# Two-layer transformer: retention, differential and memory attention, SwiGLU

A Trainium2 kernel in Tile, and a series of changes to it. Each change is traced through the code, then its result is given.

The kernel keeps activations feature-major as eight `xT` tiles of 128 by 512 and forms near-fp32 products by splitting matmul operands into a high and a low float32r part, which `mm3` multiplies in three matmuls. Python generators, one per evacuation, norm or attention unit, are interleaved with the matmul stream by `Weave`, which models the clock of each engine and thereby fixes the order in which instructions are issued. Tiles come from tagged pools; `take` and `give` count `wk`, `qk`, `zo`, `tab`, `ps` and `acc` pages against `CAP`, and the framework adds the semaphores and hands a tile its slot at its first write. The feed-forward part runs in four sub-blocks of `SUBS`: the first with direct products and `swiglu`, the others with block products on token halves whose combinations `token_halves` prepares in `tb`. The down projections of one sub-block fill the gaps of the next.

## The inputs

The reference program's inputs, by name, type and shape:

~~~text
x: float32 [1, 512, 1024]
mem: float32 [1, 256, 1024]
attn_norm_w: float32 [2, 1024]
w_in: float32 [2, 1024, 2560]
w_out: float32 [2, 1024, 1024]
mem_norm_w: float32 [1024]
w_mem_kv: float32 [2, 1024, 512]
mem_q_norm_w: float32 [2, 64]
mem_k_norm_w: float32 [2, 64]
ret_gn_w: float32 [1, 6, 128]
diff_q_norm_w: float32 [1, 64]
diff_k_norm_w: float32 [1, 64]
diff_lambda_q1: float32 [1, 64]
diff_lambda_k1: float32 [1, 64]
diff_lambda_q2: float32 [1, 64]
diff_lambda_k2: float32 [1, 64]
diff_subln_w: float32 [1, 128]
ffn_norm_w: float32 [2, 1024]
w_gate_up: float32 [2, 1024, 5632]
w_down: float32 [2, 2816, 1024]
~~~

## The kernel

This version passes the check below. Parts that the changes do not touch are left out, as marked.

~~~python
import heapq
import math
from contextlib import ExitStack
import numpy as np
import concourse.bass as bass
import concourse.tile as tile
from concourse import mybir
from concourse._compat import with_exitstack
from concourse.masks import make_identity
F32 = mybir.dt.float32
F32R = mybir.dt.float32r
AF = mybir.ActivationFunctionType
ALU = mybir.AluOpType
AX = mybir.AxisListType
P = 128
D = 1024
T = 512
M = 256
KT = D // P
TT = T // P
DEPTH = 2
H = 6
HM = 4
DH = 64
MAIN = 768
FFN = 2816
NF = FFN // P
EPS = 1e-6
LAM_INIT = 0.8 - 0.6 * math.exp(-0.3)
HALF = (slice(0, 64), slice(64, 128))
SUBS = ((0, 3), (3, 10), (10, 15), (15, 22))
HT = T // 2
KH = KT // 2
CW = 1024
C_ATT, C_FFN, C_MEM = 0, 16, 32
C_MQ, C_MK, C_GN, C_DQ, C_DK, C_SUB, C_LAM = 40, 42, 44, 50, 51, 52, 53
NPAR = C_LAM + 4 * DH
def in_blocks(layer):
    r = lambda a, n: list(range(a, a + n))
    if layer == 0:
        out = [("v1", r(1280, 256) + r(2304, 256)), ("v0", r(768, 512))]
        for p in range(3):
            out += [(f"q{p}", r(p * P, P)), (f"k{p}", r(384 + p * P, P))]
        out += [(f"g{h}", r(1536 + h * P, P)) for h in range(H)]
    else:
        q0, q1, q2 = [(f"qk{p}", r(p * 256, 256) + r(768 + p * 256, 256)) for p in range(3)]
        v0, v1, qc = ("v0", r(1536, 512)), ("v1", r(2048, 256)), ("qc", r(2304, 256))
        out = [qc, v0, q0, q1, q2, v1]
    return out
KV_AT = (2, 0)
def chunk_specs():
    specs = []
    r = lambda a, n: list(range(a, a + n))
    for l in range(DEPTH):
        for j, (name, cols) in enumerate(in_blocks(l)):
            if j == KV_AT[l]:
                for i in range(4):
                    specs.append((("kv", l, i), "w_mem_kv", l, i * 256, 2, r(0, 512)))
            n = len(cols) // P
            for i in range(n):
                specs.append((("in", l, name, i), "w_in", l, i * (D // n), KT // n, cols))
        for d in range(KT):
            specs.append((("out", l, d), "w_out", l, 0, KT, r(d * P, P)))
        for s, (f0, f1) in enumerate(SUBS):
            for f in range(f0, f1):
                for u in range(2):
                    if s == 0:
                        specs.append((("gu", l, f, u), "w_gate_up", l, 0, KT, r(u * FFN + f * P, P)))
                    else:
                        both = r(f * P, P) + r(FFN + f * P, P)
                        specs.append((("st", l, f, u), "w_gate_up", l, u * KH * P, KH, both))
    for l in range(DEPTH):
        for s, (f0, f1) in enumerate(SUBS):
            for d in range(KT):
                for z, (a, b) in enumerate(pieces(s)):
                    specs.append((("down", l, s, d, z), "w_down", l, (f0 + a) * P, b - a, r(d * P, P)))
    return specs
def pieces(s):
    n = SUBS[s][1] - SUBS[s][0]
    return (0, (n + 1) // 2), ((n + 1) // 2, n)
def gaps(s):
    n = 3 * (SUBS[s][1] - SUBS[s][0])
    places = [[] for _ in range(n + 1)]
    for i, z in enumerate((d, z) for d in range(KT) for z in range(2)):
        places[1 + i * n // (2 * KT)].append(z)
    return places
def y_tag(s, i):
    return "qk" if s % 2 else "zo" if i < 3 else "tab" if s and i == 3 else "qk"
SPECS = chunk_specs()
INDEX = {s[0]: i for i, s in enumerate(SPECS)}
RING = INDEX["down", 0, 0, 0, 0]
NOUT = 4
DELAY = {("pe", "act"): 0.20, ("pe", "dve"): 0.20, ("act", "pe"): 0.23, ("act", "dve"): 0.14,
         ("act", "pool"): 0.17, ("dve", "pe"): 0.20, ("dve", "act"): 0.13, ("dve", "pool"): 0.16,
         ("dve", "dve"): 0.12, ("pool", "pe"): 0.20, ("pool", "dve"): 0.06, ("pool", "act"): 0.08}
EARLY = 0.1
BACKLOG = 4.0
LATER = 4.0
TURNS = ("wr", "wh", "wl")
def region(ap):
    step = ap.ap[0][0]
    lo = ap.offset % step
    return ap.tensor.name, lo, lo + 1 + sum(s * (n - 1) for s, n in ap.ap[1:])
def free_size(ap):
    n = 1
    for d in ap.shape[1:]:
        n *= d
    return n
class Weave:
    def __init__(self):
        self.n, self.q = 0, []
        self.clock = {"pe": 0.0, "dve": 0.0, "act": 0.0, "pool": 0.0, "dma": 0.0}
        self.written = {}
        self.slots, self.slot, self.seen = {}, {}, {}
        self.port = {"dve": [], "pool": []}
        self.rows = 128
        self.last = self.cur = self.now = 0.0
    @property
    def t(self):
        return self.clock["pe"]
    def ready(self, *aps):
        return max([end + DELAY.get((by, "pe"), 2.0) for ap in aps for _, _, end, by in self.written[region(ap)[0]]])
    def add(self, gen, delay=0.2):
        heapq.heappush(self.q, (max(self.now, self.t) + delay, self.n, gen))
        self.n += 1
    def page(self, tag, bufs, name):
        slots = self.slots.setdefault(tag, [[0.0, "pe"] for _ in range(bufs)])
        self.slot[name] = old = slots[0] if tag in TURNS else min(slots)
        slots.append(slots.pop(0))
        self.written[name] = [(0, 1 << 20, *old)]
    def run(self, engine, us, outs, ins, port=False):
        start = self.clock[engine]
        banks = [self.seen.setdefault(region(ap)[0], {}) for ap in ins + outs if ap.tensor.name.startswith("ps_")]
# ... lines 134 to 160 left out
        self.cur = max(self.cur, end + 0.2)
    def backlog(self):
        return max(self.clock["dve"], self.clock["act"]) - max(self.now, self.t)
    def step(self):
        due, _, gen = heapq.heappop(self.q)
        self.now = max(self.now, self.t, due - EARLY)
        self.cur = 0.0
        try:
            delay = next(gen)
        except StopIteration:
            return
        due = max(self.now, self.cur) if delay is None else self.now + max(delay, EARLY + 0.1)
        heapq.heappush(self.q, (due, self.n, gen))
        self.n += 1
    def pump(self):
        self.now = self.t
        while self.q and self.q[0][0] <= self.t + EARLY:
            self.step()
    def until(self, cond):
        self.now = self.t
        for _ in range(100000):
            if cond():
                return
            self.step()
        raise RuntimeError("the side streams wait for each other")
class Engine:
    def __init__(self, weave, name, engine):
        self.weave, self.name, self.engine = weave, name, engine
    def __getattr__(self, op):
        call = getattr(self.engine, op)
        def go(out, *args, **kw):
            named = [v for k, v in kw.items() if isinstance(v, bass.AP) and k != "accum_out"]
            ins = [v for v in args if isinstance(v, bass.AP)] + named
            outs = [out] + [v for k, v in kw.items() if k == "accum_out"]
            n = free_size(ins[0] if op == "tensor_reduce" else out)
            if self.name == "pe":
                us = max(0.108, n / 2400 * (1 if op == "transpose" or kw["rhs"].dtype == F32R else 4) + 0.0134)
                if ins[0].shape[0] == 64:
                    us = 0.11 + 0.00012 * n
                us += 0.19 * (ins[0].shape[0] != self.weave.rows)
                self.weave.rows = ins[0].shape[0]
            elif self.name == "act":
                us = 0.09 + 0.00084 * n + 0.19 * ("accum_out" in kw) + 0.05 * isinstance(kw.get("scale"), bass.AP)
            elif self.name == "pool":
                us = 0.3 + 0.165 * n if kw.get("op") == ALU.pow else 0.17 + 0.0021 * n
            elif self.name == "dma":
                us = n * P * 4 / 360e3
            else:
                us = 0.07 + 0.00104 * n + 0.06 * any(free_size(v) == 1 and n > 1 for v in ins[1:])
            if self.name == "dma":
                self.weave.clock["dma"] = max(self.weave.clock["dma"], self.weave.t, self.weave.now)
            wide = [v for v in ins if free_size(v) > 1 or n == 1]
            here = [not v.tensor.name.startswith("ps_") for v in wide]
            double = sum(here) > 1 or op == "tensor_scalar" and all(here)
            port = self.name == "pool" or self.name == "dve" and double
# ... lines 216 to 219 left out
def body(ctx: ExitStack, tc: tile.TileContext, x_d, mem_d, w_d, par_d, dec_d, ali_d, out_d):
    nc = tc.nc
    const = ctx.enter_context(tc.tile_pool(name="const", bufs=1))
    sb = ctx.enter_context(tc.tile_pool(name="sb", bufs=1))
    ps = ctx.enter_context(tc.tile_pool(name="ps", bufs=1, space=bass.MemoryType.PSUM))
    W = Weave()
    V, A, G = Engine(W, "dve", nc.vector), Engine(W, "act", nc.scalar), Engine(W, "pool", nc.gpsimd)
    TE, DMA = Engine(W, "pe", nc.tensor), Engine(W, "dma", nc.sync)
    uid = [0]
    def nm(s):
        uid[0] += 1
        return f"{s}_{uid[0]}"
    def page(tag, shape, bufs, dt=F32):
        z = sb.tile(shape, dt, tag=tag, name=nm(tag), bufs=bufs)
        W.page(tag, bufs, region(z[:, 0:1])[0])
        return z
    CAP = {"wk": 13, "qk": 16, "zo": 6, "tab": 3, "ps": 8, "acc": 6, "o": 2}
    free = dict(CAP)
    banks = [0.0] * CAP["ps"]
    def need(tag, n, also=None):
        W.until(lambda: free[tag] >= n and (also is None or free[also] >= n))
        for z in (tag, also) if also else (tag,):
            free[z] -= n
    def take(**tags):
        n = tags.get("ps", 0)
        while True:
            if any(free[tag] < n_ for tag, n_ in tags.items()):
                yield 0.3
                continue
            due = max(heapq.nsmallest(n, banks), default=0.0) + 0.2
            if not n or due <= max(W.now, W.t) + EARLY:
                break
            W.cur = due
            yield
        for tag, n in tags.items():
            free[tag] -= n
    def give(tag, n):
        free[tag] += n
        if tag == "ps":
            for _ in range(n):
                heapq.heappush(banks, W.last)
    def wk(shape, dt=F32):
        return page("wk", shape, CAP["wk"], dt)
    def qk(shape, dt=F32R):
        return page("qk", shape, CAP["qk"], dt)
    def zo(shape, dt=F32):
        return page("zo", shape, CAP["zo"], dt)
    def tab(shape):
        return page("tab", shape, 3)
    def y_page(s, i):
        tag = y_tag(s, i)
        return page(tag, [P, T], CAP[tag], F32R)
    def small(n):
        return page("sm", [P, n], 32)
    def bank():
        b = ps.tile([P, 512], F32, tag="ps", name=nm("ps"), bufs=CAP["ps"])
        W.written[region(b[:, :])[0]] = [(0, 512, heapq.heappop(banks), "dve")]
        return b
    def acc():
        need("ps", 1, "acc")
        return bank()
    def f(ap):
        return ap.bitcast(F32)
    ident = const.tile([P, P], F32, name="ident")
    make_identity(nc, ident)
    ones_r = const.tile([P, P], F32R, name="ones")
    ones = f(ones_r)
    nc.vector.memset(ones, 1.0)
    mhalf = const.tile([P, 16], F32, name="mhalf")
    nc.vector.memset(mhalf, -0.5)
    mv = const.tile([P, 2, HM, 2, DH], F32R, name="mv")
    mkY = [const.tile([P, 2, M], F32R, name=f"mkY{c}") for c in range(2)]
    mkL = [const.tile([P, 2, M], F32R, name=f"mkL{c}") for c in range(2)]
    xT = [const.tile([P, T], F32, name=f"xT{k}") for k in range(KT)]
    par = const.tile([P, NPAR], F32, name="par")
    der = const.tile([P, 8], F32, name="der")
    def col(c):
        return par[:, c:c + 1]
    class Store(dict):
        def at(self, k):
            W.until(lambda: k in self)
            return self[k]
    def mm3(out, a, b, start, stop, weave=False, resume=False):
        (aH, aL), (bH, bL) = a, b
        for i, (l_, r_) in enumerate(((aH, bH), (aH, bL), (aL, bH))):
            TE.matmul(out, lhsT=l_, rhs=r_, start=start and i == 0, stop=stop and i == 2, skip_group_check=resume)
            if weave:
                W.pump()
    def mm3_pair(pair):
        for i, (l, r) in enumerate(((0, 0), (0, 1), (1, 0))):
            for out, a, b in pair:
                TE.matmul(out, lhsT=a[l], rhs=b[r], start=i == 0, stop=i == 2)
    def mm_stacked(outs, x, y, yl, xs, ys):
        for c, out in enumerate(outs):
            TE.matmul(out, lhsT=xs(x[c]), rhs=ys(y[c]), start=True, stop=False)
        for c, out in enumerate(outs):
            TE.matmul(out, lhsT=xs(x[c]), rhs=ys(yl[c]), start=False, stop=True)
    def transpose(out, src):
        TE.transpose(out, src, ident)
    def split_h(dH, src, scale=None):
        if scale is None:
            A.activation(dH, src, AF.Copy)
        else:
            A.activation(dH, src, AF.Copy, scale=scale)
    def split_l(dH, dL, src, scale=None):
        if scale is None:
            V.tensor_tensor(dL, src, f(dH), op=ALU.subtract)
        else:
            V.scalar_tensor_tensor(dL, src, scale, f(dH), op0=ALU.mult, op1=ALU.subtract)
    def split(*parts):
        for dH, _, *src in parts:
            split_h(dH, *src)
        yield
        for p in parts:
            split_l(*p)
    def stack(x, src, scale=None):
        rows = [(h, src[h]) if scale is None else (h, src[h], scale[h]) for h in HALF]
        for c, (h, *z) in enumerate(rows):
            split_h(x[c][h], *z)
        yield
        for c, (h, *z) in enumerate(rows):
            split_l(x[c][h], x[c][HALF[1 - c]], *z)
    def twice(y, yl, src, scale=None):
        rows = [(h, src[h]) if scale is None else (h, src[h], scale[h]) for h in HALF]
        for c, (h, *z) in enumerate(rows):
            for o in HALF:
                split_h(y[c][o], *z)
        yield
        for c, (h, *z) in enumerate(rows):
            for o in HALF:
                split_l(y[c][h], yl[c][o], *z)
    def power(dst, src, n):
        G.tensor_tensor(dst, src, mhalf[:, :n], op=ALU.pow)
    loaded, staged = {}, Store()
    def load_chunk(i):
        if i in loaded or i >= RING:
            return
        n = SPECS[i][4] * len(SPECS[i][5])
        raw = page("wr", [P, CW], 3)
        parts = 2 if i < 4 else 1
        cuts = [slice(j * n // parts, (j + 1) * n // parts) for j in range(parts)]
        for s in cuts:
            DMA.dma_start(raw[:, s], w_d[i][:, s])
            if i == 0:
                DMA.dma_start(xT[cuts.index(s)], x_d[cuts.index(s)])
        loaded[i] = raw, cuts, n
    begun, left = set(), set()
    def begin(i):
        if i not in begun and i < RING and SPECS[i][0][0] != "st":
            begun.add(i)
            if i < 3:
                load_chunk(i)
            W.add(split_chunk(i))
    def split_chunk(i):
# ... lines 374 to 399 left out
        load_chunk(i + 3)
    def chunk(*key, ahead=2):
        i = INDEX[key]
        for j in range(ahead + 1 if i > 2 else 2):
            begin(i + j)
        return staged.at(i)
    def xw_page():
        return page("xw", [P, T], 2 * KT, F32R)
    class Norm:
        pass
    def token_norm(srcs, ntok, out, bc=False, sq_sum=None, after=lambda: None):
        n = ntok // P
        if sq_sum is None:
# ... lines 413 to 463 left out
    class NormX:
        def __init__(self, c, bc=False, later=0.0):
            self.c, self.bc, self.xw, self.nrm, self.sums, self.later = c, bc, Store(), Norm(), 0, later
        def add(self, k):
            W.add(self.tile(k))
        def tile(self, k):
# ... lines 470 to 472 left out
            yield from split((h_, l_, xT[k], col(self.c + k)))
            self.xw[k] = h_, l_
            while k > 0 and self.sums == 0:
                yield 0.3
            if self.later:
                yield self.later
            yield from take(tab=1)
            sq = tab([P, T])
            A.activation(sq, xT[k], AF.Square)
            if k == 0:
                self.sq_sum = sq
            else:
                yield
                (V if self.later else G).tensor_tensor(self.sq_sum, self.sq_sum, sq, op=ALU.add)
                give("tab", 1)
            self.sums += 1
            if self.sums == KT:
                W.add(token_norm(None, T, self.nrm, self.bc, self.sq_sum), 0.0)
    def tok_block(layer, name, xw, evac, first=False):
        accs = []
        for i in range(4):
            wH, wL = chunk("in", layer, name, i)
            order = [(t, kk) for t in range(TT) for kk in range(2)]
            for t, kk in sorted(order, key=lambda z: z[1]) if first and i < 3 else order:
                if i == 0 and kk == 0:
                    accs.append(acc())
                k, ts = 2 * i + kk, slice(t * P, (t + 1) * P)
                xH, xL = xw.at(k)
                mm3(accs[t], (xH[:, ts], xL[:, ts]), (wH[kk], wL[kk]), k == 0, k == KT - 1, True)
                if k == KT - 1:
                    W.add(evac(t, accs[t]))
    def tok_block_half(layer, name, xw, evac):
        ws = [chunk("in", layer, name, i, ahead=2 - i) for i in range(2)]
        for t in range(TT):
            a = acc()
            ts = slice(t * P, (t + 1) * P)
            for k in range(KT):
                w = ws[k // 4]
                xH, xL = xw.at(k)
                mm3(a[:, :256], (xH[:, ts], xL[:, ts]), (w[0][k % 4], w[1][k % 4]), k == 0, k == KT - 1, True)
            W.add(evac(t, a[:, :256]))
    def feat_tile(a, w, acts, first=True, last=True, cols=slice(0, T)):
        for i, (k, store, key) in enumerate(acts):
            act = [z[:, cols] for z in store.at(key)]
            mm3(a[:, cols], (w[0][k], w[1][k]), act, first and i == 0, last and i == len(acts) - 1, True)
    def every(store, n):
        return [(k, store, k) for k in range(n)]
    def group_norm(src, em, groups, dst):
        by = lambda z: z.rearrange("p (g d) -> p g d", d=DH)
        ms, mt, q = small(groups), small(groups), small(groups)
        V.tensor_reduce(ms, by(dst), axis=AX.X, op=ALU.add)
        yield
        A.activation(mt, ms, AF.Identity, scale=1.0 / DH, bias=em)
        yield
        power(q, mt, groups)
        yield
        V.tensor_tensor(by(dst), by(src), q.unsqueeze(2).to_broadcast([P, groups, DH]), op=ALU.mult)
    def head_norm(z, po, em):
        A.activation(z, po.rearrange("p (t e) -> p t e", t=TT), AF.Square)
        yield
        ms, mt, q = small(TT), small(TT), small(TT)
        V.tensor_reduce(ms, z, axis=AX.X, op=ALU.add)
        V.scalar_tensor_tensor(mt, ms, 1.0 / P, em, op0=ALU.mult, op1=ALU.add)
        yield
        power(q, mt, TT)
        yield
        V.tensor_tensor(z, po.rearrange("p (t e) -> p t e", t=TT), q.unsqueeze(2).to_broadcast([P, TT, P]), op=ALU.mult)
# ... lines 540 to 551 left out
        def prepare(kp):
            W.cur = W.ready(flat[kp])
            yield
            ks = (2 * kp, 2 * kp + 1)
            parts = [(hs[k // n][:, k % n, :], ls[k // n][:, k % n, :]) for k in ks]
            yield from split(*((*p, srcs[k], col(C_MEM + k)) for p, k in zip(parts, ks)))
            wm.update(zip(ks, parts))
# ... lines 559 to 562 left out
    def mem_kv(layer, mem, mem_norm):
# ... lines 564 to 576 left out
        W.add(mem_side(layer, accs, flat, mem_norm))
    def mem_side(layer, accs, flat, nrm):
        parts = []
        for m in range(2):
# ... lines 581 to 629 left out
    def qc_pages():
        return page("qc", [P, 2, T], 2, F32R), page("qc", [P, 2, T], 2, F32R), []
    def mem_attention(layer, qcs, mem_norm, opage, done, pages):
        def score(st, hp, tp):
            yield from take(ps=2)
# ... lines 635 to 715 left out
    def transpose_head(z):
        tb = bank()
        for t in range(TT):
            transpose(tb[:, t * P:(t + 1) * P], z[:, t, :])
        return tb
    def retention_layer(layer, first, mem_norm):
        xw, nrm = first.xw, first.nrm
        vt = [(page("v", [P, MAIN], 8, F32R), page("v", [P, MAIN], 8, F32R)) for _ in range(TT)]
# ... lines 724 to 726 left out
        def evac_v1(t, a):
            yield from take(wk=1)
            qn = wk([P, 256])
            vH, vL = vt[t][0][:, 512:], vt[t][1][:, 512:]
            split_h(vH, a[:, :256])
            A.activation(qn, a[:, 256:512], AF.Square)
            yield
            split_l(vH, vL, a[:, :256])
            vready.add((1, t))
            yield from qc_evac(layer, t, a[:, 256:512], nrm, qcs, qn)
        def evac_v0(t, a):
            yield from split((vt[t][0][:, :512], vt[t][1][:, :512], a))
            vready.add((0, t))
            give("ps", 1)
            give("acc", 1)
# ... lines 742 to 750 left out
        W.add(free_norm(nrm, gate), 40.0)
        def evac_qk(name, a, res):
            n = 4 if name[0] == "q" else 2
            while free["qk"] < n + 5:
                yield 0.3
            yield from take(qk=n)
            pairs.add(name)
            z = [qk([P, T]) for _ in range(n)]
            yield from twice(z[:2], z[2:], a) if n == 4 else stack(z, a)
            give("ps", 1)
            give("acc", 1)
            res[name[0]] = z
        def qk_proj(p):
            res = {}
            for c in "qk":
                a = acc()
                feat_tile(a, chunk("in", layer, f"{c}{p}", 0), every(xw, KT))
                W.add(evac_qk(f"{c}{p}", a, res))
            return res
        def score(t, h, res, dec, place, got):
            c = h % 2
            n = T - t * P
# ... lines 773 to 787 left out
            got[1] += 1
        def attend(h, res):
            yield from take(tab=1, qk=5)
            dec = tab([P, T])
# ... lines 792 to 848 left out
        def out_pages():
            while free["qk"] < (2 if started[0] == H else 7 if "k2" in pairs else 13):
                yield 0.5
            yield from take(qk=2)
        def lane(p, res):
            while len(res) < 2:
                yield 0.5
            for h in (2 * p, 2 * p + 1):
                while started[0] < h or W.backlog() > BACKLOG:
                    yield 0.5
                W.add(attend(h, res))
                yield 1.0
# ... lines 861 to 881 left out
    def diff_layer(layer, xw, nrm, mem_norm):
# ... lines 883 to 886 left out
        def evac_v(i, t, a):
            while not hasattr(nrm, "r"):
                yield 0.5
            cols = slice(0, 512) if i == 0 else slice(512, MAIN)
            yield from split((vt[t][0][:, cols], vt[t][1][:, cols], a, nrm.r[:, t:t + 1]))
            give("ps", 1)
            give("acc", 1)
            vready[i].add(t)
        def evac_qk(res, t, a, ready):
            while not hasattr(nrm, "r"):
                yield 0.5
            yield from take(wk=1)
            n_ = wk([P, 512])
            A.activation(n_, a, AF.Square)
            yield
            yield from group_norm(a, nrm.em[:, t:t + 1], 8, n_)
            give("ps", 1)
            give("acc", 1)
            if t == 0:
                yield from take(qk=8)
                res.extend((qk([P, T]), qk([P, T])) for _ in range(4))
            while not res:
                yield 0.3
            yield
            yield from take(ps=1)
            pt = bank()
            for i in range(4):
                transpose(pt[:, i * P:(i + 1) * P], n_[:, i * P:(i + 1) * P])
            ts = slice(t * P, (t + 1) * P)
            yield
            yield from split(*((res[i][0][:, ts], res[i][1][:, ts], pt[:, i * P:(i + 1) * P],
                                      dqn if i < 2 else col(C_DK)) for i in range(4)))
            give("wk", 1)
            give("ps", 1)
            ready.append(t)
        def qk_proj(p):
            res, ready = [], []
            tok_block(layer, f"qk{p}", xw, lambda t, a: evac_qk(res, t, a, ready))
            W.add(lane(p, res, ready))
        def unit(h, group, qT, kT, st):
            a, g = group[-1], len(group)
            u = a // 2
            es = slice(h * P, (h + 1) * P)
            pages = st["pages"][u]
            cols = {b: slice(b * P, b * P + (b + 1) * P) if u == 0 else slice(0, (b + 1) * P) for b in group}
            pr = {b: [pages[c if u == 0 else 2 * (b - 2) + c][:, cols[b]] for c in range(2)] for b in group}
            mn, s1, rho = small(2 * g), small(2 * g), small(g)
            yield from take(ps=2)
            scs = [bank(), bank()]
            for b in group:
                st["p"][b] = pr[b][0]
                ts, keys, pair = slice(b * P, (b + 1) * P), slice(0, (b + 1) * P), []
                for c in range(2):
                    rows = slice(c * DH, (c + 1) * DH)
                    pair.append((scs[c][:, cols[b]], [z[rows, ts] for z in qT], [z[rows, keys] for z in kT]))
                mm3_pair(pair)
            if a == TT - 1:
                give("qk", 4)
            yield
            ends = []
            for i, b in enumerate(group):
                for c in range(2):
                    V.tensor_tensor_reduce(pr[b][c], scs[c][:, cols[b]], st["ali"][:, T - (b + 1) * P:], scale=1.0, scalar=3.0e38,
                                           op0=ALU.add, op1=ALU.min, accum_out=mn[:, 2 * i + c:2 * i + c + 1])
                    ends.append(W.last + 0.13)
            give("ps", 2)
            if a == TT - 1:
                give("tab", 1)
            for i, b in enumerate(group):
                for c in range(2):
                    W.cur = ends[2 * i + c]
                    yield
                    dst = st["s0"][:, b:b + 1] if c == 0 else s1[:, i:i + 1]
                    A.activation(pr[b][c], pr[b][c], AF.Exp, bias=mn[:, 2 * i + c:2 * i + c + 1], scale=-1.0, accum_out=dst)
            st["started"] = a + 1
            yield
            V.reciprocal(s1[:, g:2 * g], s1[:, :g])
            V.scalar_tensor_tensor(rho, st["s0"][:, group[0]:a + 1], lam, s1[:, g:2 * g], op0=ALU.mult, op1=ALU.mult)
            for i, b in enumerate(group):
                V.scalar_tensor_tensor(pr[b][0], pr[b][1], rho[:, i:i + 1], pr[b][0], op0=ALU.mult, op1=ALU.add)
            st["done"].update(group)
            if a % 2 == 0:
                return
            yield
            while a - 1 not in st["done"]:
                yield 0.3
            yield from take(ps=u + 1)
            parts = []
            for i in range(u + 1):
                pt = bank()
                w = 0
                for b in (2 * i, 2 * i + 1):
# ... lines 979 to 1037 left out
        def lane(p, res, ready):
            while not ready or len(lanes) < p:
                yield 0.3
            alis = []
            for i in range(2):
                yield from take(tab=1)
                alis.append(tab([P, T]))
                DMA.dma_start(alis[i], ali_d[2 * p + i])
            W.cur = W.ready(alis[0])
            yield
            for i in range(2):
                st = {"ali": alis[i], "s0": page("s0", [P, TT], 6), "av": 0, "started": 0, "p": {}, "done": set(),
                      "pages": [[], []]}
                for group in ((0, 1), (2,), (3,)):
                    a = group[-1]
                    pages = (2, 4, 0)[a - 1]
                    while free["wk"] < pages or st["started"] < group[0] or a not in ready or W.backlog() > BACKLOG:
                        yield 0.3
                    yield from take(wk=pages)
                    st["pages"][a // 2] += [wk([P, T]) for _ in range(pages)]
                    W.add(unit(2 * p + i, group, res[i], res[2 + i], st))
                    yield 0.5
            lanes.append(p)
        W.add(mem_attention(layer, qcs, mem_norm, lambda: zo([P, T], F32R), om, lambda: take(zo=2)))
        for name, _ in in_blocks(layer):
            if name == "v0":
                tok_block(layer, name, xw, lambda t, a: evac_v(0, t, a))
            elif name == "v1":
                tok_block_half(layer, name, xw, lambda t, a: evac_v(1, t, a))
            elif name == "qc":
                tok_block_half(layer, name, xw, lambda t, a: qc_evac(layer, t, a, nrm, qcs))
            else:
                qk_proj(int(name[2]))
        projected.append(True)
        return oT, om
    def add_x(d, a, cols=slice(0, T)):
        V.tensor_tensor(xT[d][:, cols], a[:, cols], xT[d][:, cols], op=ALU.add)
        give("ps", 1)
        give("acc", 1)
    def out_proj(layer, oT, om, early, norm):
        late = [(h, oT, h) for h in range(H) if h not in early]
        early = [(h, oT, h) for h in early] + [(H + i, om, i) for i in range(2)]
# ... lines 1080 to 1103 left out
    def swiglu(accs, nrm, key, ys, eng):
        while not hasattr(nrm, "bc"):
            yield 0.5
        yield from take(wk=2)
        gu = [wk([P, T]), wk([P, T])]
        for u in range(2):
            V.tensor_tensor(gu[u], accs[u], nrm.bc, op=ALU.mult)
            if u == 0:
                half = W.last
            give("ps", 1)
            give("acc", 1)
        W.cur = half + 0.13
        yield
        A.activation(gu[0], gu[0], AF.Silu)
        yield
        eng.tensor_tensor(gu[1], gu[0], gu[1], op=ALU.mult)
        yield
        yH, yL = y_page(0, key), y_page(0, key)
        yield from split((yH, yL, gu[1]))
        give("wk", 2)
        ys[key] = yH, yL
    def token_halves(layer, norm, tb):
        room = []
        for tag, n, bufs in (("v", 3, 8), ("qc", KH, 2)):
            for z in [page(tag, [P, n, HT], bufs, F32R) for _ in range(bufs)]:
                room += [z[:, i, :] for i in range(n)]
        a, b = slice(0, HT), slice(HT, T)
        def sums(j):
            while KH + j not in norm.xw:
                yield 0.5
            x1, x2 = xT[j], xT[KH + j]
            w1, w2 = col(norm.c + j), col(norm.c + KH + j)
            yield from take(wk=3)
            z = [w[:, s] for w in [wk([P, T]) for _ in range(3)] for s in (a, b)]
            A.activation(z[1], x1[:, b], AF.Copy, scale=w1)
            V.tensor_tensor(z[0], x1[:, a], x1[:, b], op=ALU.subtract)
            yield
            V.scalar_tensor_tensor(z[2], x2[:, b], w2, z[1], op0=ALU.mult, op1=ALU.subtract)
            V.scalar_tensor_tensor(z[3], x1[:, a], w1, z[2], op0=ALU.mult, op1=ALU.add)
            V.scalar_tensor_tensor(z[4], x2[:, a], w2, z[3], op0=ALU.mult, op1=ALU.subtract)
            parts = [(room.pop(), room.pop(), *src) for src in ((z[0], w1), (z[2],), (z[3], -1.0), (z[4], -1.0))]
            yield
            for part in parts:
                yield from split(part)
            give("wk", 3)
            tb[j] = [part[:2] for part in parts]
        for j in range(KH):
            W.add(sums(j), 0.0)
            yield 3.0
    def weight_ops(layer, order, ops, live):
        count, raws, sums = 0, {}, {}
        def pieces_in():
            for key in order:
                if key[0] == "down":
                    while len(raws) >= 3:
                        yield 0.3
                    yield from take(wk=1)
                    i = INDEX[key]
                    n = SPECS[i][4] * P
                    raws[key] = wk([P, T])[:, :n]
                    DMA.dma_start(raws[key], w_d[i][:, :n])
        W.add(pieces_in())
        def one(key, dH, dL, src, done):
            W.cur = max(W.ready(src), W.ready(dH) - 0.2)
            yield
            split_h(dH, src)
            yield
            split_l(dH, dL, src)
            n = dH.shape[1] // P
            ops[key] = [[z[:, k * P:(k + 1) * P] for k in range(n)] for z in (dH, dL)]
            done()
        def last(n, then):
            left_ = [n]
            def used():
                left_[0] -= 1
                if left_[0] == 0:
                    then()
            return used
        for key in order:
# ... lines 1183 to 1185 left out
            if key[0] == "down":
                while key not in raws:
                    yield 0.3
                src = raws[key]
                def done(key=key):
                    del raws[key]
                    give("wk", 1)
# ... lines 1193 to 1235 left out
    def gate_up_pair(layer, fk, norm, tb, ops, live, key, ys, fill):
        nrm = norm.nrm
        lo, hi = slice(0, HT), slice(HT, T)
        need("wk", 2)
        part = [wk([P, T]), wk([P, T])]
        st = {}
        def product(name, b, a, first, last):
            w = ops.at(("st", layer, fk, name))
            for j in range(KH):
                act = [z[:, HT * (b - 21):HT * (b - 20)] for z in norm.xw.at(KH + j)] if b in (21, 22) else \
                    [z[:, lo] for z in norm.xw.at(j)] if b == 11 else tb.at(j)[b]
                mm3(a[:, lo], (w[0][j], w[1][j]), act, first and j == 0, last and j == KH - 1, True, not first)
            live[0] -= 1
        def gate():
            while "z" not in st:
                yield 0.3
            yield from take(wk=1)
            g = st["g"] = wk([P, T])
            V.tensor_tensor(g[:, hi], st["z"][:, lo], part[0][:, hi], op=ALU.add)
            give("ps", 1)
            give("acc", 1)
            yield
            while "y" not in st:
                yield 0.2
            W.cur = W.ready(st["y"])
            yield
            V.tensor_tensor(g[:, lo], st["y"][:, lo], part[0][:, lo], op=ALU.add)
            give("ps", 1)
            give("acc", 1)
            give("wk", 1)
            V.tensor_tensor(g, g, nrm.bc, op=ALU.mult)
            yield
            A.activation(g, g, AF.Silu)
            st["gate"] = True
        def up():
            yield from take(wk=1)
            u = wk([P, T])
            V.scalar_tensor_tensor(u[:, lo], x[:, lo], -1.0, nrm.bc[:, lo], op0=ALU.mult, op1=ALU.mult)
            give("ps", 1)
            give("acc", 1)
            V.tensor_tensor(part[1][:, hi], part[1][:, lo], part[1][:, hi], op=ALU.add)
            V.scalar_tensor_tensor(u[:, hi], part[1][:, hi], -1.0, nrm.bc[:, hi], op0=ALU.mult, op1=ALU.mult)
            give("wk", 1)
            while "gate" not in st:
                yield 0.2
            yield
            V.tensor_tensor(u, st["g"], u, op=ALU.mult)
            yield
            yH, yL = y_page(*key), y_page(*key)
            yield from split((yH, yL, u))
            give("wk", 2)
            ys[key[1]] = yH, yL
        x = acc()
        product("a11", 11, x, True, True)
        A.activation(part[0][:, lo], x[:, lo], AF.Copy)
        z = acc()
        product("s1", 0, z, True, True)
        A.activation(part[1][:, hi], z[:, lo], AF.Copy)
        fill()
        product("s2", 2, x, False, True)
        A.activation(part[0][:, hi], x[:, lo], AF.Copy)
        product("s4", 22, z, False, True)
# ... lines 1298 to 1308 left out
    def ffn(layer, norm, finished):
        names = ("a11", "s1", None, "s2", "s4", None, "s3", "a12", None, "a22")
        order = []
        for s in range(1, len(SUBS) + 1):
            if s < len(SUBS):
                places = iter(gaps(s))
                for fk in range(*SUBS[s]):
                    for n_ in names:
                        order += [("st", layer, fk, n_)] if n_ else [("down", layer, s - 1, *p) for p in next(places)]
                order += [("down", layer, s - 1, *p) for p in next(places)]
            else:
                order += [("down", layer, s - 1, d, z) for d in range(KT) for z in range(2)]
        ops, live, tb, ys = Store(), [2], Store(), [Store() for _ in SUBS]
        W.add(token_halves(layer, norm, tb), 1.0)
        for i in range(*SUBS[0]):
            accs = [acc(), acc()]
            for u in range(2):
                w = chunk("gu", layer, i, u)
                if i == SUBS[0][1] - 1 and u == 1:
                    W.add(weight_ops(layer, order, ops, live), 0.0)
                feat_tile(accs[u], w, every(norm.xw, KT))
            W.add(swiglu(accs, norm.nrm, i, ys[0], V))
        live[0] -= 2
        downs = {}
        def down(s, d, z):
            if z == 0:
                downs[d] = acc()
            a, b = pieces(s)[z]
            w = ops.at(("down", layer, s, d, z))
            feat_tile(downs[d], w, [(k - a, ys[s], k) for k in range(a, b)], z == 0, z == 1)
            live[0] -= 1
            if z == 1:
                add_x(d, downs[d])
        for s in range(1, len(SUBS)):
            places = iter(gaps(s))
            def fill():
                for p in next(places):
                    down(s - 1, *p)
# ... lines 1347 to 1385 left out
    def lambda_():
        yield from take(wk=1)
        prod, lsum, lexp = wk([P, 2 * DH]), small(2), small(2)
        lv = par[:, C_LAM:].rearrange("p (a b d) -> p a b d", a=2, b=2)
        V.tensor_tensor(prod.rearrange("p (a d) -> p a d", a=2), lv[:, :, 0, :], lv[:, :, 1, :], op=ALU.mult)
        V.tensor_reduce(lsum, prod.rearrange("p (a d) -> p a d", a=2), axis=AX.X, op=ALU.add)
        give("wk", 1)
        yield
        A.activation(lexp, lsum, AF.Exp)
        yield
        V.tensor_tensor(der[:, 2:3], lexp[:, 1:2], lexp[:, 0:1], op=ALU.subtract)
        V.tensor_scalar(der[:, 2:3], der[:, 2:3], -LAM_INIT, None, op0=ALU.add)
# ... lines 1398 to 1404 left out
    def between(d):
        norms[2].add(d)
        if d == 0:
            mem.extend(mem_load(1))
# ... lines 1409 to 1426 left out
def lay_out(inp):
# ... lines 1428 to 1438 left out
    for l in range(DEPTH):
        par[:, C_ATT + 8 * l:C_ATT + 8 * l + 8] = inp["attn_norm_w"][l].reshape(KT, P).T
        par[:, C_FFN + 8 * l:C_FFN + 8 * l + 8] = inp["ffn_norm_w"][l].reshape(KT, P).T
        par[:, C_MQ + l] = np.tile(inp["mem_q_norm_w"][l], 2)
        par[:, C_MK + l] = np.tile(inp["mem_k_norm_w"][l], 2)
    par[:, C_MEM:C_MEM + 8] = inp["mem_norm_w"].reshape(KT, P).T
    par[:, C_GN:C_GN + H] = inp["ret_gn_w"][0].T
    par[:, C_DQ] = np.tile(inp["diff_q_norm_w"][0], 2)
    par[:, C_DK] = np.tile(inp["diff_k_norm_w"][0], 2)
# ... lines 1448 to 1451 left out
def kernel(**inputs):
# ... lines 1453 to 1458 left out
    aps = [nc.dram_tensor(k, a.shape, F32, kind="ExternalInput").ap() for k, a in arrays.items()]
    out = nc.dram_tensor("out_t", (KT, P, T), F32, kind="ExternalOutput").ap()
# ... lines 1461 to 1466 left out
~~~

## The check

Each version is built for the chip and then run in the instruction-level simulator with its race detector on. The run must end, and the outputs must be finite and agree with the reference within bounds. A version can fail by a data race (a PSUM bank conflict among them), a semaphore race, a deadlock, NaN or inf, wrong values, a read of memory that it has not written, or a refusal by the build. The simulator fills memory that was never written with NaN and refuses most reads of bytes that still belong to an earlier tile. Tile gives a tile its slot at its first write; tiles of one tag take their slots in the order in which the code first writes them, while other ready work may be reordered; a deadlock over slots is found when the kernel is built.

## Change 1, to the kernel above

~~~diff
--- before.py
+++ after.py
@@ -197,8 +197,6 @@
                 us = max(0.108, n / 2400 * (1 if op == "transpose" or kw["rhs"].dtype == F32R else 4) + 0.0134)
                 if ins[0].shape[0] == 64:
                     us = 0.11 + 0.00012 * n
-                us += 0.19 * (ins[0].shape[0] != self.weave.rows)
-                self.weave.rows = ins[0].shape[0]
             elif self.name == "act":
                 us = 0.09 + 0.00084 * n + 0.19 * ("accum_out" in kw) + 0.05 * isinstance(kw.get("scale"), bass.AP)
             elif self.name == "pool":
@@ -483,7 +481,7 @@
                 self.sq_sum = sq
             else:
                 yield
-                (V if self.later else G).tensor_tensor(self.sq_sum, self.sq_sum, sq, op=ALU.add)
+                G.tensor_tensor(self.sq_sum, self.sq_sum, sq, op=ALU.add)
                 give("tab", 1)
             self.sums += 1
             if self.sums == KT:
~~~

The change drops the row-switch cost from the `Weave` estimate of tensor-engine time and puts every `sq_sum` addition of `NormX.tile` on GpSimd. Two things are to be checked: whether the emission order that follows from the new `pe` clock leaves each tile of a tag a slot at its first write, and whether each `sq` page stays intact until the GpSimd addition has read it.

`take` yields while `free[tag] < n_` for any tag asked for and lowers `free` before a stream calls `page`; `give` raises it after the stream has issued its last read. The `pe` clock decides when a stream is stepped and enters none of these counts. `CAP` holds 13 `wk`, 16 `qk`, 6 `zo`, 3 `tab` and 8 `ps`, the `bufs` of those tags. `y_page` is uncounted, but adjacent sub-blocks need 14 + 2 = 16 `qk`. Under the new order a first write therefore waits only for readers issued before it.

`A.activation(sq, xT[k], AF.Square)` writes `sq` and the GpSimd addition reads it before `give("tab", 1)`. That call only lets another stream issue a page; the slot returns after every accessor of `sq`. Both operands are `tab` pages in SBUF, which GpSimd can read. `while k > 0 and self.sums == 0:` keeps all seven additions behind tile 0's square. They are elementwise, so each core rereads only its own 16 partitions of `sq_sum`.

Verdict: it passes the check.

Result: the version passed the check.

## Change 2, on top of change 1

~~~diff
--- before.py
+++ after.py
@@ -113,7 +113,6 @@
         self.written = {}
         self.slots, self.slot, self.seen = {}, {}, {}
         self.port = {"dve": [], "pool": []}
-        self.rows = 128
         self.last = self.cur = self.now = 0.0
     @property
     def t(self):
@@ -921,48 +920,46 @@
             res, ready = [], []
             tok_block(layer, f"qk{p}", xw, lambda t, a: evac_qk(res, t, a, ready))
             W.add(lane(p, res, ready))
-        def unit(h, group, qT, kT, st):
-            a, g = group[-1], len(group)
+        def unit(h, a, qT, kT, st):
+            n = (a + 1) * P
             u = a // 2
+            ts = slice(a * P, (a + 1) * P)
             es = slice(h * P, (h + 1) * P)
             pages = st["pages"][u]
-            cols = {b: slice(b * P, b * P + (b + 1) * P) if u == 0 else slice(0, (b + 1) * P) for b in group}
-            pr = {b: [pages[c if u == 0 else 2 * (b - 2) + c][:, cols[b]] for c in range(2)] for b in group}
-            mn, s1, rho = small(2 * g), small(2 * g), small(g)
+            if u == 0:
+                pr = [pages[c][:, a * P:a * P + n] for c in range(2)]
+            else:
+                pr = [pages[2 * (a - 2) + c][:, :n] for c in range(2)]
+            st["p"][a] = pr[0]
+            mn, s1, rho = small(2), small(2), small(1)
             yield from take(ps=2)
-            scs = [bank(), bank()]
-            for b in group:
-                st["p"][b] = pr[b][0]
-                ts, keys, pair = slice(b * P, (b + 1) * P), slice(0, (b + 1) * P), []
-                for c in range(2):
-                    rows = slice(c * DH, (c + 1) * DH)
-                    pair.append((scs[c][:, cols[b]], [z[rows, ts] for z in qT], [z[rows, keys] for z in kT]))
-                mm3_pair(pair)
+            scs, pair = [bank(), bank()], []
+            for c in range(2):
+                rows = slice(c * DH, (c + 1) * DH)
+                pair.append((scs[c][:, :n], [z[rows, ts] for z in qT], [z[rows, :n] for z in kT]))
+            mm3_pair(pair)
             if a == TT - 1:
                 give("qk", 4)
             yield
             ends = []
-            for i, b in enumerate(group):
-                for c in range(2):
-                    V.tensor_tensor_reduce(pr[b][c], scs[c][:, cols[b]], st["ali"][:, T - (b + 1) * P:], scale=1.0, scalar=3.0e38,
-                                           op0=ALU.add, op1=ALU.min, accum_out=mn[:, 2 * i + c:2 * i + c + 1])
-                    ends.append(W.last + 0.13)
+            for c in range(2):
+                V.tensor_tensor_reduce(pr[c], scs[c][:, :n], st["ali"][:, T - n:], scale=1.0, scalar=3.0e38,
+                                       op0=ALU.add, op1=ALU.min, accum_out=mn[:, c:c + 1])
+                ends.append(W.last + 0.13)
             give("ps", 2)
             if a == TT - 1:
                 give("tab", 1)
-            for i, b in enumerate(group):
-                for c in range(2):
-                    W.cur = ends[2 * i + c]
-                    yield
-                    dst = st["s0"][:, b:b + 1] if c == 0 else s1[:, i:i + 1]
-                    A.activation(pr[b][c], pr[b][c], AF.Exp, bias=mn[:, 2 * i + c:2 * i + c + 1], scale=-1.0, accum_out=dst)
+            for c in range(2):
+                W.cur = ends[c]
+                yield
+                dst = st["s0"][:, a:a + 1] if c == 0 else s1[:, 0:1]
+                A.activation(pr[c], pr[c], AF.Exp, bias=mn[:, c:c + 1], scale=-1.0, accum_out=dst)
             st["started"] = a + 1
             yield
-            V.reciprocal(s1[:, g:2 * g], s1[:, :g])
-            V.scalar_tensor_tensor(rho, st["s0"][:, group[0]:a + 1], lam, s1[:, g:2 * g], op0=ALU.mult, op1=ALU.mult)
-            for i, b in enumerate(group):
-                V.scalar_tensor_tensor(pr[b][0], pr[b][1], rho[:, i:i + 1], pr[b][0], op0=ALU.mult, op1=ALU.add)
-            st["done"].update(group)
+            V.reciprocal(s1[:, 1:2], s1[:, 0:1])
+            V.scalar_tensor_tensor(rho, st["s0"][:, a:a + 1], lam, s1[:, 1:2], op0=ALU.mult, op1=ALU.mult)
+            V.scalar_tensor_tensor(pr[0], pr[1], rho, pr[0], op0=ALU.mult, op1=ALU.add)
+            st["done"].add(a)
             if a % 2 == 0:
                 return
             yield
@@ -1046,14 +1043,13 @@
             for i in range(2):
                 st = {"ali": alis[i], "s0": page("s0", [P, TT], 6), "av": 0, "started": 0, "p": {}, "done": set(),
                       "pages": [[], []]}
-                for group in ((0, 1), (2,), (3,)):
-                    a = group[-1]
-                    pages = (2, 4, 0)[a - 1]
-                    while free["wk"] < pages or st["started"] < group[0] or a not in ready or W.backlog() > BACKLOG:
+                for a in range(TT):
+                    pages = 2 * (a // 2) + 2 if a % 2 == 0 else 0
+                    while free["wk"] < pages or st["started"] < a or a not in ready or W.backlog() > BACKLOG:
                         yield 0.3
                     yield from take(wk=pages)
                     st["pages"][a // 2] += [wk([P, T]) for _ in range(pages)]
-                    W.add(unit(2 * p + i, group, res[i], res[2 + i], st))
+                    W.add(unit(2 * p + i, a, res[i], res[2 + i], st))
                     yield 0.5
             lanes.append(p)
         W.add(mem_attention(layer, qcs, mem_norm, lambda: zo([P, T], F32R), om, lambda: take(zo=2)))
@@ -1132,7 +1128,7 @@
             x1, x2 = xT[j], xT[KH + j]
             w1, w2 = col(norm.c + j), col(norm.c + KH + j)
             yield from take(wk=3)
-            z = [w[:, s] for w in [wk([P, T]) for _ in range(3)] for s in (a, b)]
+            z = [wk([P, T])[:, s] for _ in range(3) for s in (a, b)]
             A.activation(z[1], x1[:, b], AF.Copy, scale=w1)
             V.tensor_tensor(z[0], x1[:, a], x1[:, b], op=ALU.subtract)
             yield
~~~

The change makes `unit` handle one query block instead of a group, drops `self.rows`, and calls `wk` inside the double comprehension of `token_halves`. Two things are to be checked: whether the `wk` tiles that `sums` writes under `take(wk=3)` all get slots among the 13, and whether `pr`, `s0` and `done` keep blocks sharing `st["pages"]` apart until the transposes read them.

`wk([P, T])[:, s]` is evaluated six times per stream under `take(wk=3)`. `z[5]` is never written and takes no slot. `z[1]` is last read by the instruction that writes `z[2]`; `z[0]`, `z[2]`, `z[3]` and `z[4]` live until `split`. A stream so holds four slots, one more than counted. By the printed costs it issues its last `split_l` a little over 3 µs after its start when no other stream delays it, and `yield 3.0` spaces the streams, so two overlap and hold at most eight. The first `swiglu` follows 48 matmuls of 0.227 µs, near 11 µs, and adds two: ten of 13.

In `unit`, blocks 0 and 1 share two pages in columns 0:128 and 128:384; block 2 uses `pages[0]` and `pages[1]`, block 3 `pages[2]` and `pages[3]`. No columns overlap, and the lane takes exactly 2 + 4 pages. Block `a` writes only column `a` of `st["s0"]`. `st["done"].add(a)` follows the last write of `pr[0]`, and an odd block waits on `while a - 1 not in st["done"]:` before transposing. `self.rows` has no reader left in the printed lines.

Verdict: it passes the check.

Result: the version passed the check.

## Change 3, on top of change 2

~~~diff
--- before.py
+++ after.py
@@ -518,8 +518,7 @@
         by = lambda z: z.rearrange("p (g d) -> p g d", d=DH)
         ms, mt, q = small(groups), small(groups), small(groups)
         V.tensor_reduce(ms, by(dst), axis=AX.X, op=ALU.add)
-        yield
-        A.activation(mt, ms, AF.Identity, scale=1.0 / DH, bias=em)
+        V.tensor_scalar(mt, ms, 1.0 / DH, em, op0=ALU.mult, op1=ALU.add)
         yield
         power(q, mt, groups)
         yield
~~~

The change computes `mt` in `group_norm` with a vector `tensor_scalar` straight after the `tensor_reduce`, replacing a yield and a scalar-engine activation. Two things are to be checked: whether `tensor_scalar` sees the finished `ms` and a written `em` and yields the same `mt`, and whether the shifted emission order still gives every `sm` and `wk` tile a slot at its first write.

`V.tensor_reduce` writes `ms`, and `V.tensor_scalar(mt, ms, 1.0 / DH, em, op0=ALU.mult, op1=ALU.add)` reads it next on the same engine. The Trainium skill's page on VectorE says that the pipeline flush alone does not make such a read safe and that a semaphore does. The framework records the read-after-write on `ms` and emits that wait; a yield shapes only the issue order. `em` is the same column `nrm.em[:, t:t + 1]` that was the activation's bias, fetched after `evac_qk` has waited for `nrm.r`. The result is `ms`/64 + `em`, the affine that Identity applied, on F32 pages.

The `sm` window of a stream runs from the write of `ms` to the last read of `q`, and loses one yield. Each `evac_qk` holds one of six `acc` counts through its `group_norm`, so these streams hold at most 6 × 3 = 18 of 32 `sm` slots. `n_` is covered by `take(wk=1)`. `sums` still starts streams 3.0 apart: two at a time, four slots each, eight of 13.

Verdict: it passes the check.

Result: the version passed the check.

## Change 4, on top of change 2

~~~diff
--- before.py
+++ after.py
@@ -82,7 +82,7 @@
     n = 3 * (SUBS[s][1] - SUBS[s][0])
     places = [[] for _ in range(n + 1)]
     for i, z in enumerate((d, z) for d in range(KT) for z in range(2)):
-        places[1 + i * n // (2 * KT)].append(z)
+        places[min(n, 1 + i * (n - 1) // (2 * KT))].append(z)
     return places
 def y_tag(s, i):
     return "qk" if s % 2 else "zo" if i < 3 else "tab" if s and i == 3 else "qk"
@@ -480,7 +480,7 @@
                 self.sq_sum = sq
             else:
                 yield
-                G.tensor_tensor(self.sq_sum, self.sq_sum, sq, op=ALU.add)
+                (V if self.later else G).tensor_tensor(self.sq_sum, self.sq_sum, sq, op=ALU.add)
                 give("tab", 1)
             self.sums += 1
             if self.sums == KT:
@@ -1143,7 +1143,7 @@
             tb[j] = [part[:2] for part in parts]
         for j in range(KH):
             W.add(sums(j), 0.0)
-            yield 3.0
+            yield 0.4
     def weight_ops(layer, order, ops, live):
         count, raws, sums = 0, {}, {}
         def pieces_in():
~~~

The change respaces the down-projection places in `gaps`, returns the later `sq_sum` additions to the vector engine, and starts the `sums` streams 0.4 apart instead of 3.0. Two things are to be checked: whether the `wk` tiles of `sums` streams running together get slots among the 13 without a cyclic wait, and whether `gaps` still places all sixteen pieces where `fill` consumes them.

`z = [wk([P, T])[:, s] for _ in range(3) for s in (a, b)]` makes six pages under `take(wk=3)`. Four streams count 12 of 13, so all pass. After `z[1]` dies at the write of `z[2]`, a full stream still holds `z[0]`, `z[2]`, `z[3]` and `z[4]`. With `yield 0.4` all four start within 1.2 µs once their `xw` tiles are ready. The first `split_l` of a stream lies behind three chained `scalar_tensor_tensor` of 0.4 µs and a `split_h`, more than 2 µs after its start.

By then streams 0 and 1 hold 4 + 4 slots, stream 3 holds `z[0]` and `z[1]`, and stream 2 holds `z[0]`, `z[2]` and `z[3]`: 13. The `z[4]` of stream 2 finds none. Streams 0 to 2 free theirs through `split_l`, stream 3 its `z[1]` through its `z[2]` write: Vector instructions issued behind that `z[4]`. `tc.manual_schedule()` keeps the Vector instructions in the written order, so each waits for the other.

`gaps` is sound: indices run from 1 to 19 of 21, or 1 to 14 of 15, and place all sixteen pieces. The build stops over `wk`.

Verdict: it deadlocks.

Result: the version deadlocked.

~~~text
DeadlockException: Deadlock detected!
Tile wk_524_2210 (needed by I-2243, InstTensorScalarPtr from kernel.py::214) is waiting for a slot of tag 'wk' of pool 'sb' (bufs=13); all of that tag's slots are held by wk_505_2178, wk_507_2180, wk_508_2181, wk_509_2182, wk_513_2191, wk_515_2193, wk_516_2194, wk_517_2195, wk_520_2206, wk_522_2208, wk_523_2209, wk_526_2219, wk_527_2220.
Tile wr_535_2271 (needed by I-2272, InstDMACopy from kernel.py::214) is waiting for a slot of tag 'wr' of pool 'sb' (bufs=3); all of that tag's slots are held by wr_483_2106, wr_487_2134, wr_532_2234.
If the tiles on a line above must be live at the same time, raise bufs= for their tag or give some of them another tag.
  line 1455, in kernel: with tile.TileContext(nc) as tc, tc.manual_schedule():
~~~

## Change 5, on top of change 2

~~~diff
--- before.py
+++ after.py
@@ -28,7 +28,7 @@
 EPS = 1e-6
 LAM_INIT = 0.8 - 0.6 * math.exp(-0.3)
 HALF = (slice(0, 64), slice(64, 128))
-SUBS = ((0, 3), (3, 10), (10, 15), (15, 22))
+SUBS = ((0, 5), (5, 11), (11, 16), (16, 22))
 HT = T // 2
 KH = KT // 2
 CW = 1024
@@ -77,15 +77,14 @@
     return specs
 def pieces(s):
     n = SUBS[s][1] - SUBS[s][0]
-    return (0, (n + 1) // 2), ((n + 1) // 2, n)
+    return (0, 3), (3, n)
 def gaps(s):
     n = 3 * (SUBS[s][1] - SUBS[s][0])
+    skip = max(0, n - 2 * KT)
     places = [[] for _ in range(n + 1)]
     for i, z in enumerate((d, z) for d in range(KT) for z in range(2)):
-        places[1 + i * n // (2 * KT)].append(z)
+        places[min(i + skip, n)].append(z)
     return places
-def y_tag(s, i):
-    return "qk" if s % 2 else "zo" if i < 3 else "tab" if s and i == 3 else "qk"
 SPECS = chunk_specs()
 INDEX = {s[0]: i for i, s in enumerate(SPECS)}
 RING = INDEX["down", 0, 0, 0, 0]
@@ -263,9 +262,6 @@
         return page("zo", shape, CAP["zo"], dt)
     def tab(shape):
         return page("tab", shape, 3)
-    def y_page(s, i):
-        tag = y_tag(s, i)
-        return page(tag, [P, T], CAP[tag], F32R)
     def small(n):
         return page("sm", [P, n], 32)
     def bank():
@@ -518,8 +514,7 @@
         by = lambda z: z.rearrange("p (g d) -> p g d", d=DH)
         ms, mt, q = small(groups), small(groups), small(groups)
         V.tensor_reduce(ms, by(dst), axis=AX.X, op=ALU.add)
-        yield
-        A.activation(mt, ms, AF.Identity, scale=1.0 / DH, bias=em)
+        V.tensor_scalar(mt, ms, 1.0 / DH, em, op0=ALU.mult, op1=ALU.add)
         yield
         power(q, mt, groups)
         yield
@@ -1112,19 +1107,18 @@
         yield
         eng.tensor_tensor(gu[1], gu[0], gu[1], op=ALU.mult)
         yield
-        yH, yL = y_page(0, key), y_page(0, key)
+        o = zo if key < 3 else qk
+        yH, yL = o([P, T], F32R), o([P, T], F32R)
         yield from split((yH, yL, gu[1]))
         give("wk", 2)
         ys[key] = yH, yL
     def token_halves(layer, norm, tb):
-        room = []
-        for tag, n, bufs in (("v", 3, 8), ("qc", KH, 2)):
-            for z in [page(tag, [P, n, HT], bufs, F32R) for _ in range(bufs)]:
-                room += [z[:, i, :] for i in range(n)]
+        while KT - 1 not in norm.xw:
+            yield 1.0
+        room = [page("v", [P, 3, HT], 8, F32R)[:, i, :] for _ in range(8) for i in range(3)]
+        room += [page("qc", [P, KH, HT], 2, F32R)[:, i, :] for _ in range(2) for i in range(KH)]
         a, b = slice(0, HT), slice(HT, T)
-        def sums(j):
-            while KH + j not in norm.xw:
-                yield 0.5
+        for j in range(KH):
             x1, x2 = xT[j], xT[KH + j]
             w1, w2 = col(norm.c + j), col(norm.c + KH + j)
             yield from take(wk=3)
@@ -1141,9 +1135,6 @@
                 yield from split(part)
             give("wk", 3)
             tb[j] = [part[:2] for part in parts]
-        for j in range(KH):
-            W.add(sums(j), 0.0)
-            yield 3.0
     def weight_ops(layer, order, ops, live):
         count, raws, sums = 0, {}, {}
         def pieces_in():
@@ -1238,7 +1229,7 @@
             for j in range(KH):
                 act = [z[:, HT * (b - 21):HT * (b - 20)] for z in norm.xw.at(KH + j)] if b in (21, 22) else \
                     [z[:, lo] for z in norm.xw.at(j)] if b == 11 else tb.at(j)[b]
-                mm3(a[:, lo], (w[0][j], w[1][j]), act, first and j == 0, last and j == KH - 1, True, not first)
+                mm3(a[:, lo], (w[0][j], w[1][j]), act, first and j == 0, last and j == KH - 1, True)
             live[0] -= 1
         def gate():
             while "z" not in st:
@@ -1275,7 +1266,8 @@
             yield
             V.tensor_tensor(u, st["g"], u, op=ALU.mult)
             yield
-            yH, yL = y_page(*key), y_page(*key)
+            o = zo if key[0] % 2 == 0 and key[1] < 3 else qk
+            yH, yL = o([P, T], F32R), o([P, T], F32R)
             yield from split((yH, yL, u))
             give("wk", 2)
             ys[key[1]] = yH, yL
@@ -1313,7 +1305,7 @@
             else:
                 order += [("down", layer, s - 1, d, z) for d in range(KT) for z in range(2)]
         ops, live, tb, ys = Store(), [2], Store(), [Store() for _ in SUBS]
-        W.add(token_halves(layer, norm, tb), 1.0)
+        W.add(token_halves(layer, norm, tb), 5.0)
         for i in range(*SUBS[0]):
             accs = [acc(), acc()]
             for u in range(2):
@@ -1321,7 +1313,7 @@
                 if i == SUBS[0][1] - 1 and u == 1:
                     W.add(weight_ops(layer, order, ops, live), 0.0)
                 feat_tile(accs[u], w, every(norm.xw, KT))
-            W.add(swiglu(accs, norm.nrm, i, ys[0], V))
+            W.add(swiglu(accs, norm.nrm, i, ys[0], G))
         live[0] -= 2
         downs = {}
         def down(s, d, z):
~~~

The change redraws `SUBS`, `pieces` and `gaps`, builds `room` by calling `page` per slice, serializes `token_halves`, drops the `resume` argument in `product`, and moves some work between engines. Two things are to be checked: whether the `room` tiles held in `tb` fit the 8 `v` and 2 `qc` slots, and whether matmuls continuing `x` and `z` after a stop are accepted without `skip_group_check`.

`page("qc", [P, KH, HT], 2, F32R)[:, i, :]` is evaluated for two values of `_` and four of `i`: eight tiles for two slots. The `v` line makes 24 tiles for eight slots. `room.pop()` takes from the end, so the first part of trip `j = 0` writes the last two `qc` tiles and fills both slots. The `split_h` of the second part, an `A.activation` into a third `qc` tile, has none.

The two held tiles are `tb[0][0]`, read by `product("s1", 0, z, True, True)` in every feature of sub-blocks 1 to 3. Before the last such read, the first feature's `s1` needs `tb[1][0]`, written in the next trip. That write stands behind the waiting activation on the Scalar engine, whose written order `tc.manual_schedule()` keeps. Two of two slots thus wait for the activation that waits for them.

The second point does not decide the result: `x`, stopped by `a11`, continues with `start` false and without `skip_group_check`; on the chip `last_mm` has no observable effect, and the printed lines do not show whether the build refuses it. Those products are issued after sub-block 0, behind the blocked `qc` write.

Verdict: it deadlocks.

Result: the version deadlocked.

~~~text
DeadlockException: Deadlock detected!
Tile wr_543_2267 (needed by I-2268, InstDMACopy from kernel.py::213) is waiting for a slot of tag 'wr' of pool 'sb' (bufs=3); all of that tag's slots are held by wr_483_2106, wr_487_2134, wr_498_2185.
Tile qc_528_2227 (needed by I-2262, InstActivation from kernel.py::213) is waiting for a slot of tag 'qc' of pool 'sb' (bufs=2); all of that tag's slots are held by qc_529_2228, qc_530_2229.
If the tiles on a line above must be live at the same time, raise bufs= for their tag or give some of them another tag.
  line 1447, in kernel: with tile.TileContext(nc) as tc, tc.manual_schedule():
~~~
